# Moving the Winograd weight sums S1 and S3 from the Vector engine to accumulating DMAs on the GpSimd queue

A Trainium2 kernel in raw Bass, reviewed for correctness before it was run.

## The reference

~~~python
import math
import jax, jax.numpy as jnp
from jax import lax
import numpy as np
D_MODEL = 2048
BATCH = 1
SEQ = 512
DEPTH = 1
N_META = 16
W_A = D_MODEL
H_A = 16
HD_A = W_A // H_A
CONV_A = 4
LRU_C = 8.0
W_B = D_MODEL
CONV_B = 31
EPS = 1e-6
SPLIT_SIZES = (W_A, W_A, W_B, W_B, W_B, D_MODEL, D_MODEL)
N_IN = sum(SPLIT_SIZES)
SPLIT_IDX = tuple(int(v) for v in np.cumsum(SPLIT_SIZES)[:-1])
kernel_name = "hybrid_rglru_conformer_conv_block"
def rms_norm(x, g):
    xf = x.astype(jnp.float32)
    y = xf * lax.rsqrt(jnp.mean(xf * xf, axis=-1, keepdims=True) + EPS)
    return (y * g.astype(jnp.float32)).astype(x.dtype)
def layer_norm(x, g, b):
    xf = x.astype(jnp.float32)
    mu = jnp.mean(xf, axis=-1, keepdims=True)
    xc = xf - mu
    var = jnp.mean(xc * xc, axis=-1, keepdims=True)
    y = xc * lax.rsqrt(var + EPS) * g.astype(jnp.float32) + b.astype(jnp.float32)
    return y.astype(x.dtype)
def causal_depthwise_conv(x, w, b):
    k, c = w.shape
    out = lax.conv_general_dilated(
        x, w[:, None, :].astype(x.dtype), window_strides=(1,), padding=[(k - 1, 0)],
        dimension_numbers=("NWC", "WIO", "NWC"), feature_group_count=c)
    return out + b.astype(x.dtype)
def rg_lru(x, w_r, b_r, w_i, b_i, lam):
    bsz, t, c = x.shape
    xh = x.reshape(bsz, t, H_A, HD_A)
    r = jax.nn.sigmoid(jnp.einsum("bthi,hij->bthj", xh, w_r).reshape(bsz, t, c) + b_r)
    i = jax.nn.sigmoid(jnp.einsum("bthi,hij->bthj", xh, w_i).reshape(bsz, t, c) + b_i)
    log_a = -LRU_C * r.astype(jnp.float32) * jax.nn.softplus(-lam.astype(jnp.float32))
    a = jnp.exp(log_a)
    mult = jnp.sqrt(jnp.maximum(-jnp.expm1(2.0 * log_a), 0.0))
    u = mult * (i * x).astype(jnp.float32)
    def combine(left, right):
        a1, b1 = left
        a2, b2 = right
        return a1 * a2, a2 * b1 + b2
    _, h = lax.associative_scan(combine, (a, u), axis=1)
    return h.astype(x.dtype)
def setup_inputs(seed: int = 0) -> dict:
    key = jax.random.key(seed)
    ks = jax.random.split(key, 24)
    f32 = jnp.float32
    nrm = lambda k, shape, s: (jax.random.normal(k, shape, f32) * s).astype(f32)
    x = jax.random.normal(ks[0], (BATCH, SEQ, D_MODEL), f32)
    meta = nrm(ks[1], (N_META, D_MODEL), 1.0)
    norm_g = 1.0 + nrm(ks[2], (DEPTH, D_MODEL), 0.05)
    w_in = nrm(ks[3], (DEPTH, D_MODEL, N_IN), D_MODEL ** -0.5)
    conv_a_w = nrm(ks[4], (DEPTH, CONV_A, W_A), CONV_A ** -0.5)
    conv_a_b = nrm(ks[5], (DEPTH, W_A), 0.02)
    w_rg = nrm(ks[6], (DEPTH, H_A, HD_A, HD_A), HD_A ** -0.5)
    b_rg = nrm(ks[7], (DEPTH, W_A), 0.02)
    w_ig = nrm(ks[8], (DEPTH, H_A, HD_A, HD_A), HD_A ** -0.5)
    b_ig = nrm(ks[9], (DEPTH, W_A), 0.02)
    a_c = jax.random.uniform(ks[10], (DEPTH, W_A), f32, 0.9, 0.999)
    s = a_c ** (1.0 / LRU_C)
    lru_lambda = jnp.log(s) - jnp.log1p(-s)
    conv_b_w = nrm(ks[11], (DEPTH, CONV_B, W_B), CONV_B ** -0.5)
    conv_b_b = nrm(ks[12], (DEPTH, W_B), 0.02)
    ln_b_g = 1.0 + nrm(ks[13], (DEPTH, W_B), 0.05)
    ln_b_b = nrm(ks[14], (DEPTH, W_B), 0.02)
    w_proj_a = nrm(ks[15], (DEPTH, W_A, D_MODEL), W_A ** -0.5)
    w_proj_b = nrm(ks[16], (DEPTH, W_B, D_MODEL), W_B ** -0.5)
    w_out = nrm(ks[17], (DEPTH, D_MODEL, D_MODEL), D_MODEL ** -0.5)
    final_g = 1.0 + nrm(ks[18], (D_MODEL,), 0.05)
    return {"x": x, "meta": meta, "norm_g": norm_g, "w_in": w_in,
            "conv_a_w": conv_a_w, "conv_a_b": conv_a_b, "w_rg": w_rg, "b_rg": b_rg,
            "w_ig": w_ig, "b_ig": b_ig, "lru_lambda": lru_lambda,
            "conv_b_w": conv_b_w, "conv_b_b": conv_b_b, "ln_b_g": ln_b_g, "ln_b_b": ln_b_b,
            "w_proj_a": w_proj_a, "w_proj_b": w_proj_b, "w_out": w_out, "final_g": final_g}
def reference(x, meta, norm_g, w_in, conv_a_w, conv_a_b, w_rg, b_rg, w_ig, b_ig, lru_lambda,
              conv_b_w, conv_b_b, ln_b_g, ln_b_b, w_proj_a, w_proj_b, w_out, final_g):
    bsz = x.shape[0]
    meta_b = jnp.broadcast_to(meta.astype(x.dtype)[None], (bsz, N_META, x.shape[-1]))
    h = jnp.concatenate([meta_b, x], axis=1)
    for l in range(DEPTH):
        hn = rms_norm(h, norm_g[l])
        z = jnp.einsum("btd,dn->btn", hn, w_in[l])
        xa, sa, vb, gb, sb, ma, mb = jnp.split(z, SPLIT_IDX, axis=-1)
        ya = causal_depthwise_conv(xa, conv_a_w[l], conv_a_b[l])
        ya = rg_lru(ya, w_rg[l], b_rg[l], w_ig[l], b_ig[l], lru_lambda[l])
        ya = ya * jax.nn.silu(sa)
        pa = jnp.einsum("btc,cd->btd", ya, w_proj_a[l])
        yb = vb * jax.nn.sigmoid(gb)
        yb = causal_depthwise_conv(yb, conv_b_w[l], conv_b_b[l])
        yb = jax.nn.silu(layer_norm(yb, ln_b_g[l], ln_b_b[l])) * jax.nn.silu(sb)
        pb = jnp.einsum("btc,cd->btd", yb, w_proj_b[l])
        merged = jax.nn.sigmoid(ma) * pa + jax.nn.sigmoid(mb) * pb
        h = h + jnp.einsum("btd,de->bte", merged, w_out[l])
    out = rms_norm(h, final_g)
    return out[:, N_META:, :]
_drawn_inputs = setup_inputs
def setup_inputs(seed=0):
    import zlib
    import numpy as np
    out = dict(_drawn_inputs(seed))
    spreads = {}
    factors = {'norm_g': 2.763,
     'b_rg': 32.829,
     'b_ig': 26.697,
     'conv_b_b': 8.0,
     'ln_b_g': 4.932,
     'ln_b_b': 8.0}
    for name, (base, spread) in spreads.items():
        noise = np.random.default_rng([zlib.crc32(name.encode()), seed]).standard_normal(out[name].shape)
        drawn = base * np.exp(spread * noise) if base else spread * noise
        out[name] = __import__('jax').numpy.asarray(drawn.astype(out[name].dtype))
    for name, factor in factors.items():
        out[name] = (out[name] * factor).astype(out[name].dtype)
    return out
~~~

## The kernel before

This version passed the check below.

Parts that the change does not touch are left out, as marked.

~~~python
from contextlib import ExitStack
import concourse.bass as bass
from concourse import mybir
ALU = mybir.AluOpType
ACT = mybir.ActivationFunctionType
F32 = mybir.dt.float32
F32R = mybir.dt.float32r
ds = bass.ds
P = 128
EPS = 1e-6
LRU_C = 8.0
BODY = 16
RING = 2
NORM_G, CONV_A_B, B_R, B_I, LAMBDA, CONV_B_B, LN_G, LN_B = range(8)
CONV_A_W = 8
PER_BRANCH_BODY = 80
WARM_UP = 18
SERIES = 8
def plus(base, n):
    return base + n if n else base
def wait(engine, semaphore, value):
    if not (isinstance(value, int) and value <= 0):
# ... lines 23 to 37 left out
def hybrid_trunk(nc, x, x_channels, meta_channels, parameters, w_in, w_rg, w_ig, w_proj_a, w_proj_b, w_out,
                 final_g, kernel_a, kernel_b, conv_spill, gated_a_spill, out):
    D = x.shape[2]
    SEQ = x.shape[1]
    META = meta_channels.shape[2]
    T = META + SEQ
    HALF = T // 2
    HS = SEQ // 2
    KH = D // P // 2
    CT = D // P
    TT = SEQ // P
    KA, KB = kernel_a, kernel_b
    CONV_B_W = CONV_A_W + KA
    ROWS = CONV_B_W + KB
    DECAY, HALF_DECAY, COLS = ROWS, ROWS + 1, ROWS + 2
    PAIRS = CT // 2
    QUADS = CT // 4
    assert (CT, TT, w_in.shape[0]) == (16, 4, 1) and T % 4 == 0
    COL_XA, COL_SA, COL_VB, COL_GB, COL_SB, COL_MA, COL_MB = (n * D for n in range(7))
# ... lines 57 to 63 left out
    with ctx:
        def sb(name, shape, dt=F32):
            return ctx.enter_context(nc.sbuf_tensor(name, shape, dt))
        def sem(name):
            return ctx.enter_context(nc.semaphore(name))
# ... lines 69 to 113 left out
        with ExitStack() as branch_only:
            gate_hi, gate_lo = (branch_only.enter_context(nc.sbuf_tensor(n, [P, 2, 2, P], F32R))
                                for n in ("gate_hi", "gate_lo"))
            c_hi, c_lo = (branch_only.enter_context(nc.sbuf_tensor(n, [P, HALF], F32R)) for n in ("c_hi", "c_lo"))
        aux = sb("aux", [P, 3 * HS + 2 * SEQ])
        e1, u2, u3 = (aux[:, n * HS:(n + 1) * HS] for n in range(3))
        ln = aux[:, 3 * HS:].rearrange("p (t s) -> p t s", t=2)
        blocks = region[:, :].rearrange("p (b k n) -> p b k n", b=4, k=KH)
        sums3 = raw[:, :, :].rearrange("p s (k n) -> p s k n", k=KH)
        psum = ctx.enter_context(nc.psum_tensor("psum", [P, 8, 512], F32))
        sum_sq, rms, rstd = stats[:, 0:16], stats[:, 16:24], stats[:, 24:32]
# ... lines 125 to 136 left out
        raw_loaded = [sem(f"raw_loaded{s}") for s in range(RING)]
        hi_ready, lo_ready, multiplied = sem("hi_ready"), sem("lo_ready"), sem("multiplied")
        xa_copied, conv_a_done, c_hi_ready, c_lo_ready = (
            sem("xa_copied"), sem("conv_a_done"), sem("c_hi_ready"), sem("c_lo_ready"))
        gate_loaded, gate_hi_ready, gate_lo_ready = (
            sem("gate_loaded"), sem("gate_hi_ready"), sem("gate_lo_ready"))
        gates_multiplied, gates_read = sem("gates_multiplied"), sem("gates_read")
        sa_sigmoid, sa_silu, decay_ready, root_ready = (
            sem("sa_sigmoid"), sem("sa_silu"), sem("decay_ready"), sem("root_ready"))
        ya_ready, ya_spilled = sem("ya_ready"), sem("ya_spilled")
        t_summed, t_hi_ready, t_lo_ready = sem("t_summed"), sem("t_hi_ready"), sem("t_lo_ready")
        gb_sigmoid, vb_gated = sem("gb_sigmoid"), sem("vb_gated")
        conv_b_done, conv_b_spilled = sem("conv_b_done"), sem("conv_b_spilled")
        summed, mean_ready = sem("summed"), sem("mean_ready")
        total_cleared = sem("total_cleared")
        block_loaded = [sem(f"block_loaded{n}") for n in range(4)]
        s1_ready, s2_ready, s3_ready, s4_ready = (sem(f"s{n}_ready") for n in range(1, 5))
        e1_ready, u2_ready, u3_ready = sem("e1_ready"), sem("u2_ready"), sem("u3_ready")
        c11_ready, c12_ready, c21_ready, c22_ready = (sem(f"c{n}_ready") for n in (11, 12, 21, 22))
        o_gated, o_spilled = sem("o_gated"), [sem(f"o_spilled{n}") for n in range(2)]
        sb_silu, yb_ready = sem("sb_silu"), sem("yb_ready")
        ln_loaded, ln_centred, ln_squared = sem("ln_loaded"), sem("ln_centred"), sem("ln_squared")
        var_ready, std_ready, rstd_ready = sem("var_ready"), sem("std_ready"), sem("rstd_ready")
        ln_recentred, ln_scaled, ln_silu = sem("ln_recentred"), sem("ln_scaled"), sem("ln_silu")
        ya_loaded = [sem(f"ya_loaded{n}") for n in range(4)]
        ya_hi, ya_lo = sem("ya_hi"), sem("ya_lo")
        sig_loaded = [sem(f"sig_loaded{s}") for s in range(2)]
        m_ready, yb_loaded, yb_hi, yb_lo = sem("m_ready"), sem("yb_loaded"), sem("yb_hi"), sem("yb_lo")
        gated_b, merged_raw, merged_hi, merged_ready = (
            sem("gated_b"), sem("merged_raw"), sem("merged_hi"), sem("merged_ready"))
        g_loaded = sem("g_loaded")
        last_multiplied, gained = sem("last_multiplied"), sem("gained")
# ... lines 169 to 172 left out
        NORM_TILES = {5: range(0, 3), 6: range(3, 5), 8: range(5, 8), 9: range(8, 12), 10: range(12, CT)}
        LO_BY_DVE = 3
        STD, NV = 3, 3 * PAIRS - 3
        C0 = PAIRS * BODY
        W0 = C0 + 4 * STD
        A0 = W0 + 7 * NV
        B0 = A0 + 4 * PAIRS
        O0 = B0 + 4 * PAIRS
        W_COLS = (COL_MA, COL_MB, COL_SB)
        def w_column(w):
            return W_COLS[w // PAIRS] + 256 * (w % PAIRS)
        def slot(n):
            return (n - W0) % 4 if W0 <= n < A0 else (n - A0) % RING if n >= A0 else n % RING
        def raw_count(n):
            return n // RING + 1 if n < W0 else W0 // RING + (n - A0) // RING + 1
        def chunk_free(n):
            if W0 <= n < W0 + 4:
                return min(n, W0)
            if A0 <= n < A0 + RING:
                return max(k for k in range(W0, A0) if slot(k) == slot(n)) + 1
            return n + 1 - (4 if W0 <= n < A0 else RING)
        def winograd_operands(v):
            one, two = (blocks[:, 2 * (v % 2) + h] for h in range(2))
            a11, a21, a12, a22 = one[:, :, 0:P], one[:, :, P:], two[:, :, 0:P], two[:, :, P:]
            return a11, a21, a12, a22, sums3[:, v % 2]
        o_slots = wide[:, :].rearrange("p (s t n) -> p s t n", s=2, t=2)
        A11, S2, S1, S3, A12, A22, S4 = range(7)
        T_N1, T_T3, T_T4, T_T2 = range(4)
        LAST = D // 512 - 1
        spill = {n: nc.dram_tensor(f"{n}_spill", (CT, P, SEQ), F32, kind="Internal").ap() for n in ("ma", "mb")}
        spill["sb"] = conv_spill
        OUT_STREAM = [divmod(n - n // 4, 8) if n % 4 < 3 else (LAST, n // 4) for n in range(2 * BODY)]
# ... lines 205 to 207 left out
        def _(sp):
            def body(b, sources, x_too=False):
                for p, source in enumerate(sources):
                    if x_too and p < 4:
                        for n in (2 * p, 2 * p + 1):
                            sp.dma_start(channels[:, 2 * n:2 * n + 2, :], x_channels[:, 2 * n:2 * n + 2, :])\
                                .then_inc(x_loaded[n], 16)
                    wait(sp, lo_ready, plus(b * BODY, p + 1 - RING))
                    width = source.shape[2]
                    to = raw[:, p % RING, :].rearrange("p (k n) -> p k n", n=width)
                    sp.dma_start(to, source).then_inc(raw_loaded[p % RING], 16)
            def columns(view, start):
                return [view[:, 4 * q:4 * q + 4, ds(start, 256)] for q in range(4)]
            def branch_body(i, x_too=False):
                body(i, [c for col in (COL_XA, COL_SA, COL_GB, COL_VB)
                         for c in columns(w_in_v, plus(i * 256, col))], x_too)
            sp.dma_start(meta_x, meta_channels).then_inc(meta_loaded, 16)
            sp.dma_start(params[:, :, :], parameters).then_inc(params_loaded, 16)
            branch_body(0, x_too=True)
            with sp.Fori(1, PAIRS) as i:
                branch_body(i)
            def load_chunk(n, source):
                k = n if n < W0 else n - A0
                if A0 <= n < A0 + RING:
                    sp.wait_ge(lo_ready, W0 + 7 * (NV - 1 - (NV - 1 - k) % 2) + S3 + 1)
                else:
                    sp.wait_ge(lo_ready, n + 1 - RING)
                width = source.shape[2]
                sp.dma_start(raw[:, k % RING, :].rearrange("p (k n) -> p k n", n=width), source)\
                    .then_inc(raw_loaded[k % RING], 16)
            def load_blocks(v, h):
                if v < 2:
                    if v == 0:
                        sp.wait_ge(ya_ready, CT)
                    else:
                        sp.wait_ge(vb_gated, CT)
                        sp.wait_ge(conv_b_spilled, 16 * PAIRS)
                        sp.wait_ge(summed, CT)
                        sp.wait_ge(t_lo_ready, 2 * KH)
                elif h == 0:
                    sp.wait_ge(s4_ready, v - 1)
                else:
                    sp.wait_ge(lo_ready, W0 + 7 * (v - 1))
                b = 2 * (v % 2) + h
                sp.dma_start(blocks[:, b], w_in_v[:, KH * h:KH * (h + 1), ds(w_column(STD + v), 256)])\
                    .then_inc(block_loaded[b], 16)
            def load_ya(n):
                if n in (0, 2):
                    sp.wait_ge(s4_ready, NV - 1 + n // 2)
                else:
                    sp.wait_ge(lo_ready, W0 + 7 * (NV - 1 + n // 2))
                sp.wait_ge(ya_spilled, 16 * PAIRS)
                r = ya_tile(4 * n)
                sp.dma_start(channels[:, r:r + 4], gated_a_spill[4 * n:4 * n + 4].rearrange("t p s -> p t s"))\
                    .then_inc(ya_loaded[n], 16)
            for n in range(C0, W0):
                load_chunk(n, w_in_v[:, 4 * (n % 4):4 * (n % 4) + 4, ds(w_column((n - C0) // 4), 256)])
                if n == C0 + 4:
                    load_blocks(0, 0)
                    load_blocks(0, 1)
            for v in range(1, NV):
                load_blocks(v, 0)
                load_blocks(v, 1)
            load_ya(0)
            load_ya(1)
            for m in range(8 * PAIRS):
                n = A0 + m
                i, g = (m // 4) % PAIRS, m % 4
                load_chunk(n, (w_pa_v if n < B0 else w_pb_v)[:, 4 * g:4 * g + 4, 256 * i:256 * i + 256])
                if m == 1:
                    load_ya(2)
                    load_ya(3)
            for i, (n, g) in enumerate(OUT_STREAM):
                load_chunk(O0 + i, w_out_v[:, 2 * g:2 * g + 2, n * 512:(n + 1) * 512])
            for t in range(TT):
                for h in range(2):
                    sp.wait_ge(out_ready[h], t + 1)
                    sp.dma_start(out_v[t][:, h * D // 2:(h + 1) * D // 2], tokens[:, t, h * D // 2:(h + 1) * D // 2])\
                        .then_inc(out_stored, 16)
            sp.wait_ge(out_stored, 16 * 2 * TT)
        @block.gpsimd
        def _(pool):
            pool.memset(average[:, :], 1.0 / D).then_inc(average_ready, 1)
            def load_gates(i):
                wait(pool, gate_lo_ready, i)
                for g, w in enumerate((w_rg, w_ig)):
                    pool.dma_start(gate_raw[:, g], w[0, ds(2 * i, 2)].rearrange("h p j -> p h j"))\
                        .then_inc(gate_loaded, 16)
            def spill_conv(i):
                pool.wait_ge(conv_b_done, 2 * i)
                pool.dma_start(conv_spill[ds(2 * i - 2, 2)].rearrange("t p s -> p t s"), conv_b)\
                    .then_inc(conv_b_spilled, 16)
            def spill_ya(i):
                pool.wait_ge(ya_ready, plus(2 * i, 2))
                pool.dma_start(gated_a_spill[ds(2 * i, 2)].rearrange("t p s -> p t s"), silu_sa)\
                    .then_inc(ya_spilled, 16)
            def spill_o(w):
                name, i = ("ma", "mb", "sb")[w // PAIRS], w % PAIRS
                if name == "sb":
                    pool.wait_ge(yb_ready, i + 1)
                else:
                    pool.wait_ge(o_gated, w + 1)
                    if w >= STD:
                        pool.wait_ge(c11_ready, w - STD + 1)
                pool.dma_start(spill[name][2 * i:2 * i + 2].rearrange("t p s -> p t s"), o_slots[:, w % 2])\
                    .then_inc(o_spilled[w % 2], 16)
            def load_ln(i):
                pool.dma_start(ln, conv_spill[2 * i:2 * i + 2].rearrange("t p s -> p t s")).then_inc(ln_loaded, 16)
            for j in range(1, CT):
                pool.wait_ge(x_squared, j + 1)
                wait(pool, x_summed, j - 1)
                pool.tensor_tensor(total[:, :], total[:, :], squares[:, j % 3, :], ALU.add).then_inc(x_summed, 1)
            pool.wait_ge(meta_lo, 1)
            load_gates(0)
            for j in range(LO_BY_DVE, CT):
                pool.wait_ge(norm_hi, j + 1)
                pool.tensor_tensor(x_lo[:, j, META:T], channels[:, j, :], x_hi[:, j, META:T].bitcast(F32),
                                   ALU.subtract).then_inc(norm_lo_pool, 1)
            with pool.Fori(1, PAIRS) as i:
                load_gates(i)
                spill_ya(i + -1)
                spill_conv(i)
            spill_ya(PAIRS - 1)
            spill_o(0)
            spill_o(1)
            spill_conv(PAIRS)
            spill_o(2)
            pool.wait_ge(conv_b_spilled, 16 * PAIRS)
            pool.wait_ge(gates_multiplied, 4 * PAIRS)
            for v in range(1, NV):
                w = STD + v
                if v <= PAIRS:
                    pool.wait_ge(summed, CT + 2 * (v - 1))
                    load_ln(v - 1)
                spill_o(w - 1)
                if w - 1 >= 2 * PAIRS - 1:
                    i = w - 2 * PAIRS
                    pool.wait_ge(yb_ready, i)
                    pool.wait_ge(summed, 2 * CT)
                    load_ln(i)
            spill_o(3 * PAIRS - 1)
            def load_sigmoid(name, i):
                s = i % 2
                if name == "ma" and i < 2:
                    pool.wait_ge(o_spilled[s], 16 * 3 * PAIRS // 2)
                elif name == "ma":
                    pool.wait_ge(m_ready, i - 1)
                elif i < 2:
                    pool.wait_ge(m_ready, PAIRS - 1 + i)
                else:
                    pool.wait_ge(merged_raw, 2 * i - 2)
                pool.dma_start(pairs[:, s], spill[name][2 * i:2 * i + 2].rearrange("t p s -> p t s"))\
# ... lines 360 to 376 left out
        def _(pe):
            def multiply(b, p, tiles, group, raw_x=False):
                n = plus(b * BODY, p)
                s = slot(n) if isinstance(n, int) else p % RING
                def passes(weights, parts):
                    for k in range(4):
# ... lines 383 to 394 left out
                passes(w_hi_v, (0, 1))
                pe.wait_ge(lo_ready, plus(n, 1))
                passes(w_lo_v, (0,)).then_inc(multiplied, 1)
            def natural(j):
# ... lines 399 to 405 left out
            def product(v, q, bank, operand, more):
# ... lines 407 to 416 left out
                passes(hi, (0, 1), not more, False)
                pe.wait_ge(lo_ready, n + 1)
                passes(lo, (0,), False, True).then_inc(multiplied, 1)
            def x_block(h, t):
# ... lines 421 to 423 left out
            def unit(v):
# ... lines 425 to 433 left out
                if v == 0:
                    pe.wait_ge(t_hi_ready, 2 * KH)
                    pe.wait_ge(t_lo_ready, 2 * KH)
                product(v, S2, b, t_block(T_T2), False)
                wait(pe, c12_ready, v - 1)
# ... lines 439 to 508 left out
            PA_BANKS = (0, 6, 2, 4)
            for i in range(PAIRS):
                if i == 0:
                    pe.wait_ge(c11_ready, NV - 1)
                    pe.wait_ge(c21_ready, NV - 1)
                elif i == 1:
                    pe.wait_ge(ln_scaled, PAIRS)
                elif i in (2, 3):
                    pe.wait_ge(c11_ready, NV)
                    pe.wait_ge(c12_ready, NV)
                else:
                    pe.wait_ge(m_ready, i - 3)
# ... lines 521 to 552 left out
            pe.wait_ge(hi_ready, O0 + len(OUT_STREAM))
            pe.wait_ge(lo_ready, O0 + len(OUT_STREAM))
            for t in range(TT):
                for j in range(CT):
# ... lines 557 to 562 left out
        def _(act):
# ... lines 564 to 687 left out
                        for t in range(2):
                            act.activation(sig_gb[:, t, :].rearrange("p (h n) -> p h n", h=2),
                                           psum[:, 2 * t:2 * t + 2, 0:HALF], ACT.Sigmoid).then_inc(gb_sigmoid, 1)
            def chunk_hi(n):
                act.wait_ge(raw_loaded[slot(n)], 16 * raw_count(n))
                act.wait_ge(multiplied, chunk_free(n))
                act.activation(w_hi[:, slot(n), :], raw[:, slot(n), :], ACT.Copy).then_inc(hi_ready, 1)
            def operand_hi(v, q):
                n = W0 + 7 * v + q
                a11, a21, a12, a22, s3 = winograd_operands(v)
                one, two = 2 * (v % 2), 2 * (v % 2) + 1
                if q == A11:
                    act.wait_ge(block_loaded[one], 16 * (v // 2 + 1))
                elif q in (A12, A22):
                    act.wait_ge(block_loaded[two], 16 * (v // 2 + 1))
                else:
                    act.wait_ge({S1: s1_ready, S2: s2_ready, S3: s3_ready, S4: s4_ready}[q], v + 1)
                act.wait_ge(multiplied, chunk_free(n))
                source = {A11: a11, S2: a11, S1: a21, S3: s3, A12: a12, A22: a22, S4: a12}[q]
                act.activation(cut_slots(slot(n))[0], source.rearrange("p (r h) n -> p r h n", h=2), ACT.Copy)\
                    .then_inc(hi_ready, 1)
            def gate_std(w):
                act.wait_ge(multiplied, C0 + 4 * w + 4)
                if w < 2:
                    act.wait_ge(ya_spilled, 16 * PAIRS)
                    act.wait_ge(gate_lo_ready, PAIRS)
                    act.wait_ge(t_lo_ready, 2 * KH)
                else:
                    act.wait_ge(o_spilled[w % 2], 16)
                b = 3 * (w % 2)
                act.activation(o_slots[:, w % 2], psum[:, b:b + 2, :], ACT.Sigmoid).then_inc(o_gated, 1)
            def o_flat(w):
                return o_slots[:, w % 2].rearrange("p t n -> p (t n)")
            def gate_c11(v):
                w = STD + v
                act.wait_ge(multiplied, W0 + 7 * v + A12 + 1)
                act.wait_ge(o_spilled[w % 2], 16 * (w // 2))
                act.activation(o_flat(w)[:, 0:HS], psum[:, 3 * (w % 2), 0:HS],
                               ACT.Silu if w >= 2 * PAIRS else ACT.Sigmoid).then_inc(c11_ready, 1)
            def gate_rest(v):
                w = STD + v
                act.wait_ge(c22_ready, v + 1)
                act.wait_ge(c21_ready, v + 1)
                act.wait_ge(c12_ready, v + 1)
                rest = o_flat(w)[:, HS:]
                if w >= 2 * PAIRS:
                    act.activation(rest, rest, ACT.Silu).then_inc(sb_silu, 1)
                else:
                    act.activation(rest, rest, ACT.Sigmoid).then_inc(o_gated, 1)
            def copy_e1(v):
                act.wait_ge(multiplied, W0 + 7 * v + A11 + 1)
                wait(act, c21_ready, v)
                act.activation(e1, psum[:, 3 * ((STD + v) % 2), 0:HS], ACT.Copy).then_inc(e1_ready, 1)
            def square_ln(u):
                act.wait_ge(ln_centred, u + 1)
# ... lines 743 to 749 left out
            def ya_cut_hi(u):
                act.wait_ge(ya_loaded[u // 2], 16)
                if u % 2 == 0:
                    act.wait_ge(multiplied, W0 + 7 * (NV - 1) + (S2, S1, S3, A22)[u // 2] + 1)
                r, y = ya_tile(2 * u), y_tile(2 * u)
                act.activation(y_hi[:, y:y + 2, :], channels[:, r:r + 2, :], ACT.Copy).then_inc(ya_hi, 1)
# ... lines 756 to 856 left out
        def _(dve):
            steps = Steps(dve, dve_done)
            def cut_lo(b, p):
                dve.wait_ge(hi_ready, plus(b * BODY, p + 1))
                dve.tensor_tensor(w_lo[:, p % RING, :], raw[:, p % RING, :], w_hi[:, p % RING, :].bitcast(F32),
                                  ALU.subtract).then_inc(lo_ready, 1)
            def group_done(b, chunks):
                dve.wait_ge(multiplied, plus(b * BODY, chunks))
            TAPS = [0, 3, 3, 3, 3, 1, 1, 3, 2, 3, 2, 3, 3, 1, 0, 0]
# ... lines 866 to 884 left out
            def add_total(i):
                for t in range(2):
                    dve.wait_ge(conv_b_done, plus(2 * i, t - 1))
                    wait(dve, summed, plus(2 * i, t - 2))
                    dve.tensor_tensor(total[:, :], total[:, :], conv_b[:, t, :], ALU.add).then_inc(summed, 1)
            def t_sums(j):
                def half(view, h):
# ... lines 892 to 1009 left out
            def branch_end(i, taps):
                for p in range(12, BODY):
# ... lines 1012 to 1018 left out
                    if p == 14:
                        factor = []
                        for t in range(2):
                            dve.wait_ge(root_ready, plus(2 * i, t + 1))
                            steps.done(gated[t])
                            factor.append(steps(dve.scalar_tensor_tensor(
                                conv_a[:, t, :], decay[:, t, :], 1.0, rec[:, t, :], ALU.add, ALU.mult)))
                        for t in range(2):
                            steps.done(factor[t])
                            factor[t] = steps(dve.tensor_tensor(inp[:, t, :], inp[:, t, :], conv_a[:, t, :], ALU.mult))
                    if p == 15:
                        state = []
                        for t in range(2):
                            steps.done(factor[t])
                            state.append(steps(dve.tensor_tensor_scan(
                                rec[:, t, :], decay[:, t, :], inp[:, t, :], 0.0, ALU.mult, ALU.add)))
                        for t in range(2):
                            steps.done(state[t])
# ... lines 1037 to 1050 left out
                                      psum[:, 4 + 2 * t:6 + 2 * t, 0:HALF], ALU.mult).then_inc(vb_gated, 1)
            def channel(j):
                return channels[:, ds(j, 1), :].rearrange("p a s -> p (a s)")
            def chunk_lo(n):
                dve.wait_ge(hi_ready, n + 1)
                dve.tensor_tensor(w_lo[:, slot(n), :], raw[:, slot(n), :], w_hi[:, slot(n), :].bitcast(F32),
                                  ALU.subtract).then_inc(lo_ready, 1)
            def operand_lo(v, q):
                n = W0 + 7 * v + q
                a11, a21, a12, a22, s3 = winograd_operands(v)
                source = {A11: a11, S2: a11, S1: a21, S3: s3, A12: a12, A22: a22, S4: a12}[q]
                hi, lo = cut_slots(slot(n))
                dve.wait_ge(hi_ready, n + 1)
                dve.tensor_tensor(lo, source.rearrange("p (r h) n -> p r h n", h=2), hi.bitcast(F32), ALU.subtract)\
                    .then_inc(lo_ready, 1)
            def sum_s3(v):
                a11, a21, a12, a22, s3 = winograd_operands(v)
                dve.wait_ge(block_loaded[2 * (v % 2)], 16 * (v // 2 + 1))
                dve.tensor_tensor(s3, a11, a21, ALU.add).then_inc(s3_ready, 1)
            def sum_s1(v):
                a11, a21, a12, a22, s3 = winograd_operands(v)
                dve.wait_ge(block_loaded[2 * (v % 2) + 1], 16 * (v // 2 + 1))
                dve.tensor_tensor(a21, a21, a22, ALU.add).then_inc(s1_ready, 1)
            def sum_s2(v):
                a11, a21, a12, a22, s3 = winograd_operands(v)
                dve.wait_ge(s1_ready, v + 1)
                dve.tensor_tensor(a11, a11, a21, ALU.add).then_inc(s2_ready, 1)
            def sum_s4(v):
                a11, a21, a12, a22, s3 = winograd_operands(v)
                dve.wait_ge(s2_ready, v + 1)
                dve.tensor_tensor(a12, a12, a11, ALU.add).then_inc(s4_ready, 1)
            def bank(v, n):
                return psum[:, 3 * ((STD + v) % 2) + n, 0:HS]
            def quarter(v, row, t):
                return o_slots[:, (STD + v) % 2, row, t * HS:(t + 1) * HS]
            def read_u2(v):
                dve.wait_ge(multiplied, W0 + 7 * v + S2 + 1)
                dve.wait_ge(e1_ready, v + 1)
                dve.tensor_tensor(u2, e1, bank(v, 1), ALU.subtract).then_inc(u2_ready, 1)
            def read_c22(v):
                w = STD + v
                dve.wait_ge(multiplied, W0 + 7 * v + S3 + 1)
                dve.tensor_tensor(u3, bank(v, 1), e1, ALU.subtract).then_inc(u3_ready, 1)
                dve.wait_ge(u3_ready, v + 1)
                dve.wait_ge(o_spilled[w % 2], 16 * (w // 2))
                dve.tensor_tensor(quarter(v, 1, 1), u3, bank(v, 2), ALU.subtract).then_inc(c22_ready, 1)
            def read_c21(v):
                dve.wait_ge(multiplied, W0 + 7 * v + A22 + 1)
                dve.tensor_tensor(quarter(v, 1, 0), bank(v, 1), e1, ALU.subtract).then_inc(c21_ready, 1)
            def read_c12(v):
                dve.wait_ge(multiplied, W0 + 7 * v + S4 + 1)
                dve.wait_ge(u2_ready, v + 1)
                dve.tensor_tensor(quarter(v, 0, 1), u2, bank(v, 2), ALU.add).then_inc(c12_ready, 1)
            def mean_of(n):
                return psum[:, n:n + 1, :].broadcast_to([P, 2, SEQ])
# ... lines 1106 to 1108 left out
            def add_squares(u):
                dve.wait_ge(ln_squared, u + 1)
                for t in range(2):
                    dve.wait_ge(summed, CT + 2 * u + t)
                    dve.tensor_tensor(total[:, :], total[:, :], ln[:, t, :], ALU.add).then_inc(summed, 1)
            def centre(i):
                dve.wait_ge(ln_loaded, 16 * (PAIRS + i + 1))
# ... lines 1116 to 1119 left out
            def gate_yb(i):
                w = 2 * PAIRS + i
                dve.wait_ge(ln_silu, 2 * i + 2)
                dve.wait_ge(sb_silu, i + 1)
                dve.wait_ge(c11_ready, w - STD + 1)
                dve.tensor_tensor(o_slots[:, w % 2], o_slots[:, w % 2], ln, ALU.mult).then_inc(yb_ready, 1)
            def ya_cut_lo(u):
# ... lines 1127 to 1130 left out
            def unit(v):
                i = STD + v - 2 * PAIRS - 1
                if v:
                    read_c22(v - 1)
                operand_lo(v, A11)
                sum_s2(v)
                if 2 <= v <= PAIRS + 1:
                    add_squares(v - 2)
                operand_lo(v, S2)
                if v:
                    read_c21(v - 1)
                if i >= 0:
                    centre(i)
                operand_lo(v, S1)
                if v:
                    read_c12(v - 1)
                if i >= 0:
                    scale(i)
                operand_lo(v, S3)
                if 1 <= v <= PAIRS:
                    centre_for_variance(v - 1)
                operand_lo(v, A12)
                sum_s4(v)
                read_u2(v)
                operand_lo(v, A22)
                if v == 0:
                    dve.wait_ge(mean_ready, 1)
                    dve.memset(total[:, :], 0.0).then_inc(total_cleared, 1)
                    dve.wait_ge(total_cleared, 1)
                if v == PAIRS + 1:
                    dve.wait_ge(std_ready, 1)
                    dve.reciprocal(psum[:, 6, :], psum[:, 6, :]).then_inc(rstd_ready, 1)
                    dve.wait_ge(rstd_ready, 1)
                if v + 1 < NV:
                    sum_s3(v + 1)
                if i >= 0:
                    gate_yb(i)
                operand_lo(v, S4)
                if v + 1 < NV:
                    sum_s1(v + 1)
            def gate_pa(i):
                dve.wait_ge(multiplied, A0 + 4 * i + 4)
                dve.wait_ge(sig_loaded[i % 2], 16 * (i // 2 + 1))
                b = (0, 6, 2, 4)[i % 4]
                dve.tensor_tensor(channels[:, 2 * i:2 * i + 2, :], pairs[:, i % 2], psum[:, b:b + 2, :], ALU.mult)\
                    .then_inc(m_ready, 1)
            def yb_cut_lo(u):
                dve.wait_ge(yb_hi, u + 1)
                dve.tensor_tensor(x_lo[:, 2 * u:2 * u + 2, META:], ln, x_hi[:, 2 * u:2 * u + 2, META:].bitcast(F32),
                                  ALU.subtract).then_inc(yb_lo, 1)
            def merge(i):
                dve.wait_ge(multiplied, B0 + 4 * i + 4)
                dve.wait_ge(sig_loaded[i % 2], 16 * (PAIRS // 2 + i // 2 + 1))
                for t in range(2):
                    dve.tensor_tensor(pairs[:, i % 2, t, :], pairs[:, i % 2, t, :], psum[:, 2 * (i % 4) + t, :],
                                      ALU.mult).then_inc(gated_b, 1)
                for t in range(2):
                    dve.wait_ge(gated_b, 2 * i + t + 1)
                    dve.wait_ge(m_ready, i + 1)
                    dve.tensor_tensor(channels[:, 2 * i + t, :], channels[:, 2 * i + t, :], pairs[:, i % 2, t, :],
                                      ALU.add).then_inc(merged_raw, 1)
            def merged_cut_lo(i):
                dve.wait_ge(merged_hi, i + 1)
                dve.tensor_tensor(y_lo[:, 2 * i:2 * i + 2, :], channels[:, 2 * i:2 * i + 2, :],
                                  y_hi[:, 2 * i:2 * i + 2, :].bitcast(F32), ALU.subtract).then_inc(merged_ready, 1)
            def add_residual(n, t):
                rows = tokens[:, t, n * 512:(n + 1) * 512]
                dve.wait_ge(x_reloaded[t], 16)
                dve.tensor_tensor(rows, rows, psum[:, 4 * (n % 2) + t, :], ALU.add).then_inc(residual_added, 1)
            def apply_gain(n):
                dve.wait_ge(g_loaded, 16)
# ... lines 1202 to 1236 left out
            def decay_columns():
# ... lines 1238 to 1243 left out
                for n in range(SERIES - 2, 0, -1):
                    one_step(dve.scalar_tensor_tensor(series, series, 1.0 / (2 * n + 1), s2, ALU.add, ALU.mult))
                one_step(dve.scalar_tensor_tensor(series, series, 1.0, s, ALU.add, ALU.mult))
                one_step(dve.scalar_tensor_tensor(soft, series, 2.0, soft, ALU.mult, ALU.add))
                one_step(dve.tensor_scalar(half_soft, soft, LRU_C / 2, None, ALU.mult))
                one_step(dve.tensor_scalar(soft, soft, -LRU_C, None, ALU.mult))
            dve.memset(eps, EPS).then_inc(eps_ready, 1)
            dve.wait_ge(meta_squared, 1)
            dve.tensor_reduce(stats[:, 0:META], meta_squares.rearrange("p j m -> p m j"), mybir.AxisListType.X,
                              ALU.add).then_inc(meta_summed, 1)
            dve.wait_ge(params_loaded, 16)
            dve.wait_ge(meta_rms, 1)
# ... lines 1256 to 1267 left out
                assert steps.n == PER_BRANCH_BODY, steps.n
            steps.at(start + (PAIRS - 1) * PER_BRANCH_BODY)
            TAPS[:] = [2, 3, 3, 3, 3, 3, 3, 3, 3, 3, 2, 0]
            assert sum(TAPS) == KB
            taps = [None, None]
            for n in range(C0, W0):
                p = n - C0
                chunk_lo(n)
                if p == 0:
                    one_step(dve.tensor_copy(conv_cols[:, :, :], lru_cols[:, :, :]))
                    t_sums(KH - 1)
                conv_b_taps(PAIRS, p, taps)
                if p == 4:
                    t_lo_of(KH - 1)
                if p == 11:
                    sum_s3(0)
                    sum_s1(0)
                    add_total(PAIRS)
            for v in range(NV):
                unit(v)
            read_c22(NV - 1)
            for u in range(4):
                ya_cut_lo(u)
            for m in range(4 * PAIRS):
                chunk_lo(A0 + m)
                if m == 0:
                    read_c21(NV - 1)
                    for u in range(4, 8):
                        ya_cut_lo(u)
                if m == 1:
                    read_c12(NV - 1)
                if m == 2:
                    centre(PAIRS - 1)
# ... lines 1301 to 1315 left out
            for i, (n, g) in enumerate(OUT_STREAM):
                dve.wait_ge(hi_ready, O0 + i + 1)
                hi, lo = ((w[:, 2 * g:2 * g + 2, META:] for w in (x_hi, x_lo)) if n == LAST else
                          (w[:, g % RING, :].rearrange("p (k n) -> p k n", k=2) for w in (w_hi, w_lo)))
                dve.tensor_tensor(lo, raw[:, i % RING, :].rearrange("p (k n) -> p k n", k=2), hi.bitcast(F32),
                                  ALU.subtract).then_inc(lo_ready, 1)
                if (n, g) == (0, 1):
                    merge(PAIRS - 1)
# ... lines 1324 to 1348 left out
def kernel(x, meta, norm_g, w_in, conv_a_w, conv_a_b, w_rg, b_rg, w_ig, b_ig, lru_lambda, conv_b_w, conv_b_b,
# ... lines 1350 to 1363 left out
    for name, value in inputs.items():
        a = np.ascontiguousarray(value)
        arrays[f"in_{name}"] = a
        args.append(nc.dram_tensor(f"in_{name}", a.shape, mybir.dt.from_np(a.dtype), kind="ExternalInput").ap())
    args += [conv_a_w.shape[1], conv_b_w.shape[1]]
    for name in ("conv_b_spill", "gated_a_spill"):
        args.append(nc.dram_tensor(name, (d // P, P, seq), F32, kind="Internal").ap())
    args.append(nc.dram_tensor("out_0", x.shape, F32, kind="ExternalOutput").ap())
# ... lines 1372 to 1375 left out
~~~

## The change

The change takes two of the four weight additions of each Winograd unit off the Vector engine. S1 is formed by a GpSimd DMA that adds the a22 block from DRAM onto a21 in SBUF. S3 is formed by loading a21 into the free `raw` ring slot and adding a11 from DRAM onto it. The loads are issued one unit ahead, so that the sums are ready when the operand splits need them.

~~~diff
--- before.py
+++ after.py
@@ -149,9 +149,10 @@
         conv_b_done, conv_b_spilled = sem("conv_b_done"), sem("conv_b_spilled")
         summed, mean_ready = sem("summed"), sem("mean_ready")
         total_cleared = sem("total_cleared")
         block_loaded = [sem(f"block_loaded{n}") for n in range(4)]
-        s1_ready, s2_ready, s3_ready, s4_ready = (sem(f"s{n}_ready") for n in range(1, 5))
+        s1_summed, s2_ready, s3_loaded, s3_summed, s4_ready = (
+            sem("s1_summed"), sem("s2_ready"), sem("s3_loaded"), sem("s3_summed"), sem("s4_ready"))
         e1_ready, u2_ready, u3_ready = sem("e1_ready"), sem("u2_ready"), sem("u3_ready")
         c11_ready, c12_ready, c21_ready, c22_ready = (sem(f"c{n}_ready") for n in (11, 12, 21, 22))
         o_gated, o_spilled = sem("o_gated"), [sem(f"o_spilled{n}") for n in range(2)]
         sb_silu, yb_ready = sem("sb_silu"), sem("yb_ready")
@@ -250,8 +251,11 @@
                     sp.wait_ge(lo_ready, W0 + 7 * (v - 1))
                 b = 2 * (v % 2) + h
                 sp.dma_start(blocks[:, b], w_in_v[:, KH * h:KH * (h + 1), ds(w_column(STD + v), 256)])\
                     .then_inc(block_loaded[b], 16)
+            def load_s3(v):
+                sp.wait_ge(lo_ready, W0 + v - 1 if v < 2 else W0 + 7 * (v - 2) + S3 + 1)
+                sp.dma_start(sums3[:, v % 2], w_in_v[:, 0:KH, ds(w_column(STD + v) + P, P)]).then_inc(s3_loaded, 16)
             def load_ya(n):
                 if n in (0, 2):
                     sp.wait_ge(s4_ready, NV - 1 + n // 2)
                 else:
@@ -264,9 +268,11 @@
                 load_chunk(n, w_in_v[:, 4 * (n % 4):4 * (n % 4) + 4, ds(w_column((n - C0) // 4), 256)])
                 if n == C0 + 4:
                     load_blocks(0, 0)
                     load_blocks(0, 1)
+            load_s3(0)
             for v in range(1, NV):
+                load_s3(v)
                 load_blocks(v, 0)
                 load_blocks(v, 1)
             load_ya(0)
             load_ya(1)
@@ -310,8 +316,15 @@
                     if w >= STD:
                         pool.wait_ge(c11_ready, w - STD + 1)
                 pool.dma_start(spill[name][2 * i:2 * i + 2].rearrange("t p s -> p t s"), o_slots[:, w % 2])\
                     .then_inc(o_spilled[w % 2], 16)
+            def add_blocks(v):
+                pool.wait_ge(block_loaded[2 * (v % 2)], 16 * (v // 2 + 1))
+                pool.dma_start(blocks[:, 2 * (v % 2), :, P:], w_in_v[:, KH:, ds(w_column(STD + v) + P, P)],
+                               accum_op=ALU.add).then_inc(s1_summed, 16)
+                pool.wait_ge(s3_loaded, 16 * (v + 1))
+                pool.dma_start(sums3[:, v % 2], w_in_v[:, 0:KH, ds(w_column(STD + v), P)],
+                               accum_op=ALU.add).then_inc(s3_summed, 16)
             def load_ln(i):
                 pool.dma_start(ln, conv_spill[2 * i:2 * i + 2].rearrange("t p s -> p t s")).then_inc(ln_loaded, 16)
             for j in range(1, CT):
                 pool.wait_ge(x_squared, j + 1)
@@ -329,14 +342,18 @@
                 spill_conv(i)
             spill_ya(PAIRS - 1)
             spill_o(0)
             spill_o(1)
+            add_blocks(0)
             spill_conv(PAIRS)
+            add_blocks(1)
             spill_o(2)
             pool.wait_ge(conv_b_spilled, 16 * PAIRS)
             pool.wait_ge(gates_multiplied, 4 * PAIRS)
             for v in range(1, NV):
                 w = STD + v
+                if v + 1 < NV:
+                    add_blocks(v + 1)
                 if v <= PAIRS:
                     pool.wait_ge(summed, CT + 2 * (v - 1))
                     load_ln(v - 1)
                 spill_o(w - 1)
@@ -699,10 +716,12 @@
                 if q == A11:
                     act.wait_ge(block_loaded[one], 16 * (v // 2 + 1))
                 elif q in (A12, A22):
                     act.wait_ge(block_loaded[two], 16 * (v // 2 + 1))
+                elif q in (S1, S3):
+                    act.wait_ge(s1_summed if q == S1 else s3_summed, 16 * (v + 1))
                 else:
-                    act.wait_ge({S1: s1_ready, S2: s2_ready, S3: s3_ready, S4: s4_ready}[q], v + 1)
+                    act.wait_ge(s2_ready if q == S2 else s4_ready, v + 1)
                 act.wait_ge(multiplied, chunk_free(n))
                 source = {A11: a11, S2: a11, S1: a21, S3: s3, A12: a12, A22: a22, S4: a12}[q]
                 act.activation(cut_slots(slot(n))[0], source.rearrange("p (r h) n -> p r h n", h=2), ACT.Copy)\
                     .then_inc(hi_ready, 1)
@@ -1062,19 +1081,11 @@
                 hi, lo = cut_slots(slot(n))
                 dve.wait_ge(hi_ready, n + 1)
                 dve.tensor_tensor(lo, source.rearrange("p (r h) n -> p r h n", h=2), hi.bitcast(F32), ALU.subtract)\
                     .then_inc(lo_ready, 1)
-            def sum_s3(v):
-                a11, a21, a12, a22, s3 = winograd_operands(v)
-                dve.wait_ge(block_loaded[2 * (v % 2)], 16 * (v // 2 + 1))
-                dve.tensor_tensor(s3, a11, a21, ALU.add).then_inc(s3_ready, 1)
-            def sum_s1(v):
-                a11, a21, a12, a22, s3 = winograd_operands(v)
-                dve.wait_ge(block_loaded[2 * (v % 2) + 1], 16 * (v // 2 + 1))
-                dve.tensor_tensor(a21, a21, a22, ALU.add).then_inc(s1_ready, 1)
             def sum_s2(v):
                 a11, a21, a12, a22, s3 = winograd_operands(v)
-                dve.wait_ge(s1_ready, v + 1)
+                dve.wait_ge(s1_summed, 16 * (v + 1))
                 dve.tensor_tensor(a11, a11, a21, ALU.add).then_inc(s2_ready, 1)
             def sum_s4(v):
                 a11, a21, a12, a22, s3 = winograd_operands(v)
                 dve.wait_ge(s2_ready, v + 1)
@@ -1160,15 +1171,11 @@
                 if v == PAIRS + 1:
                     dve.wait_ge(std_ready, 1)
                     dve.reciprocal(psum[:, 6, :], psum[:, 6, :]).then_inc(rstd_ready, 1)
                     dve.wait_ge(rstd_ready, 1)
-                if v + 1 < NV:
-                    sum_s3(v + 1)
                 if i >= 0:
                     gate_yb(i)
                 operand_lo(v, S4)
-                if v + 1 < NV:
-                    sum_s1(v + 1)
             def gate_pa(i):
                 dve.wait_ge(multiplied, A0 + 4 * i + 4)
                 dve.wait_ge(sig_loaded[i % 2], 16 * (i // 2 + 1))
                 b = (0, 6, 2, 4)[i % 4]
@@ -1279,10 +1286,8 @@
                 conv_b_taps(PAIRS, p, taps)
                 if p == 4:
                     t_lo_of(KH - 1)
                 if p == 11:
-                    sum_s3(0)
-                    sum_s1(0)
                     add_total(PAIRS)
             for v in range(NV):
                 unit(v)
             read_c22(NV - 1)
~~~

## The check

The check is the build for the chip, then a run in the instruction-level simulator with its race detector on. The run must end, and the outputs must be finite and agree with the reference within bounds. The ways it can end:

A. it passes
B. a data race: two accesses to the same memory (SBUF, PSUM or DRAM) that nothing orders, a PSUM bank conflict among them
C. a semaphore race: a wait that different increments can meet, or an increment or clear that is not ordered with a wait and can change what the wait sees
D. deadlock or hang: instructions wait on each other for ever, whether the build finds the cycle, the simulator stops, or the run times out
E. NaN or inf turns up in an output or on the way
F. wrong values: finite, but they differ from the reference by more than the check allows
G. a read of memory that was never written or still holds another tile's data, or an access out of bounds
H. the build refuses the kernel: no space, an operand or instruction that the hardware rules do not allow, or a check of the builder such as low-precision accumulation
I. the chip stops the program with an error

## The review, before the run

Constants: PAIRS=8, STD=3, NV=21, KH=8, C0=128, W0=140, A0=287.

**Values and layout.** `blocks[:, 2 * (v % 2), :, P:]` is a21, and its DMA source `w_in_v[:, KH:, ds(w_column(STD + v) + P, P)]` is a22, so S1 = a21 + a22. `load_s3` fetches a21 and the accumulate adds a11, both with k in 0..7, so S3 = a11 + a21. Shapes agree at [128, 8, 128]. The operands are fp32, and GpSimd is the engine allowed to accumulate. S3 now takes a11 from DRAM, so the in-place `sum_s2` cannot disturb it. Safe.

**`raw` slots reused as `sums3`.** `load_s3(0)` waits for lo_ready 139 and `load_s3(1)` for 140. These are the last reads of slots 0 and 1, by chunks 138 and 139. For v≥2 the wait is `W0 + 7 * (v - 2) + S3 + 1`, the last read of the same slot. Safe.

**`blocks`.** The S1 accumulate waits for `block_loaded[2 * (v % 2)]`. The next load into that block waits for `s4_ready` at v-1, after every read of the old a11 and a21. The DVE's dropped wait on the second block is covered, because `operand_lo(v, A12)` waits on ACT's hi_ready, which follows `block_loaded[two]`. Safe.

**Deadlock.** `add_blocks(0)` needs `load_s3(0)`, hence chunk_lo(138). In the code shown, that does not depend on `spill_conv(PAIRS)`, which Pool now issues later. `add_blocks(1)` needs blocks (1,0), hence conv_b_spilled=128, which Pool has already issued. In trip v, `add_blocks(v + 1)` needs sum_s4(v-1) and operand_lo(v-1, S3). Unit v-1 uses the sums that Pool issued in trip v-2 and ln loads of trip v-1 at the latest. No cycle found. Each of the three semaphores gets 21 × 16 increments, so the totals match.

**The new DMA semaphores: least trust.** `s3_loaded`, `s1_summed` and `s3_summed` are single semaphores, and their waits use the running value `16 * (v + 1)`. That is sound only if the DMA of unit v has completed before the DMA of unit v+1 is issued.

- `s3_loaded`: SP issues `load_s3(0)` at lo_ready 139 and `load_s3(1)` at 140. Between the two lies only chunk_lo(139), which does not depend on the first transfer. Both loads can be in flight when Pool waits for 16. Increments from the second load can fill that count while part of slot 0 has not landed, and the accumulate then works on incomplete data.
- `load_s3(v + 1)` waits for operand_lo(v-1, S3), which says nothing about load v.
- `s1_summed`: `add_blocks(1)` waits for block_loaded[2]. That follows conv_b_spilled, summed and t_lo_ready. Later, `add_blocks(v + 1)` is ordered after sum_s4(v-1), hence after the accumulate of v-1 but not always that of v. Both ACT and `sum_s2` wait on this ambiguous count.
- `s3_summed`: orders are again proven at distance two, but not always between neighbours.

The Trainium skill's "DMA: Bandwidth & Descriptors" says that a DMA's 16 increments arrive as its engines finish. Two in-flight DMAs sharing a semaphore can therefore satisfy the earlier wait early, and the same queue does not order completions. The earlier code shown keeps to this rule: `raw_loaded` has RING semaphores, `block_loaded` four, `o_spilled` two, `ya_loaded` four and `x_loaded` one per transfer. Its single counters such as `ln_loaded` carry one DMA at a time or, like `out_stored`, are awaited as a total. The new counters run two deep and are not split by v % 2.

A race detector that does not take same-queue DMAs as completing in order should object to the first such wait, most likely `s3_loaded` ≥ 16 or `s1_summed` ≥ 16. If it assumes FIFO completion, the version should pass. The fault could also be reported as a data race on `raw`.

Chances: A 22%, B 9%, C 57%, D 4%, E 1%, F 2%, G 1%, H 3%, I 1%.

Forecast: C

## The result

The version failed with a semaphore race.

~~~text
SemaphoreRace: SP (I-258) increments semaphore 173:s3_loaded from 16 to 32 and is not ordered after Pool (I-725)'s wait for it >= 16, which can be met by SP (I-256) (incremented it to 16) and also by this update: on hardware the wait may pass after either.
~~~

## The repair

A later version passed the same check. Against the failing version:

~~~diff
--- before.py
+++ after.py
@@ -145,19 +145,20 @@
             sem("sa_sigmoid"), sem("sa_silu"), sem("decay_ready"), sem("root_ready"))
         ya_ready, ya_spilled = sem("ya_ready"), sem("ya_spilled")
         t_summed, t_hi_ready, t_lo_ready = sem("t_summed"), sem("t_hi_ready"), sem("t_lo_ready")
         gb_sigmoid, vb_gated = sem("gb_sigmoid"), sem("vb_gated")
         conv_b_done, conv_b_spilled = sem("conv_b_done"), sem("conv_b_spilled")
         summed, mean_ready = sem("summed"), sem("mean_ready")
         total_cleared = sem("total_cleared")
         block_loaded = [sem(f"block_loaded{n}") for n in range(4)]
         s1_summed, s2_ready, s3_loaded, s3_summed, s4_ready = (
-            sem("s1_summed"), sem("s2_ready"), sem("s3_loaded"), sem("s3_summed"), sem("s4_ready"))
+            [sem(f"s1_summed{n}") for n in range(2)], sem("s2_ready"), [sem(f"s3_loaded{n}") for n in range(2)],
+            [sem(f"s3_summed{n}") for n in range(2)], sem("s4_ready"))
         e1_ready, u2_ready, u3_ready = sem("e1_ready"), sem("u2_ready"), sem("u3_ready")
         c11_ready, c12_ready, c21_ready, c22_ready = (sem(f"c{n}_ready") for n in (11, 12, 21, 22))
         o_gated, o_spilled = sem("o_gated"), [sem(f"o_spilled{n}") for n in range(2)]
         sb_silu, yb_ready = sem("sb_silu"), sem("yb_ready")
         ln_loaded, ln_centred, ln_squared = sem("ln_loaded"), sem("ln_centred"), sem("ln_squared")
         var_ready, std_ready, rstd_ready = sem("var_ready"), sem("std_ready"), sem("rstd_ready")
         ln_recentred, ln_scaled, ln_silu = sem("ln_recentred"), sem("ln_scaled"), sem("ln_silu")
         ya_loaded = [sem(f"ya_loaded{n}") for n in range(4)]
         ya_hi, ya_lo = sem("ya_hi"), sem("ya_lo")
@@ -248,19 +249,19 @@
                 elif h == 0:
                     sp.wait_ge(s4_ready, v - 1)
                 else:
                     sp.wait_ge(lo_ready, W0 + 7 * (v - 1))
                 b = 2 * (v % 2) + h
                 sp.dma_start(blocks[:, b], w_in_v[:, KH * h:KH * (h + 1), ds(w_column(STD + v), 256)])\
                     .then_inc(block_loaded[b], 16)
             def load_s3(v):
                 sp.wait_ge(lo_ready, W0 + v - 1 if v < 2 else W0 + 7 * (v - 2) + S3 + 1)
-                sp.dma_start(sums3[:, v % 2], w_in_v[:, 0:KH, ds(w_column(STD + v) + P, P)]).then_inc(s3_loaded, 16)
+                sp.dma_start(sums3[:, v % 2], w_in_v[:, 0:KH, ds(w_column(STD + v) + P, P)]).then_inc(s3_loaded[v % 2], 16)
             def load_ya(n):
                 if n in (0, 2):
                     sp.wait_ge(s4_ready, NV - 1 + n // 2)
                 else:
                     sp.wait_ge(lo_ready, W0 + 7 * (NV - 1 + n // 2))
                 sp.wait_ge(ya_spilled, 16 * PAIRS)
                 r = ya_tile(4 * n)
                 sp.dma_start(channels[:, r:r + 4], gated_a_spill[4 * n:4 * n + 4].rearrange("t p s -> p t s"))\
                     .then_inc(ya_loaded[n], 16)
@@ -314,22 +315,22 @@
                 else:
                     pool.wait_ge(o_gated, w + 1)
                     if w >= STD:
                         pool.wait_ge(c11_ready, w - STD + 1)
                 pool.dma_start(spill[name][2 * i:2 * i + 2].rearrange("t p s -> p t s"), o_slots[:, w % 2])\
                     .then_inc(o_spilled[w % 2], 16)
             def add_blocks(v):
                 pool.wait_ge(block_loaded[2 * (v % 2)], 16 * (v // 2 + 1))
                 pool.dma_start(blocks[:, 2 * (v % 2), :, P:], w_in_v[:, KH:, ds(w_column(STD + v) + P, P)],
-                               accum_op=ALU.add).then_inc(s1_summed, 16)
-                pool.wait_ge(s3_loaded, 16 * (v + 1))
+                               accum_op=ALU.add).then_inc(s1_summed[v % 2], 16)
+                pool.wait_ge(s3_loaded[v % 2], 16 * (v // 2 + 1))
                 pool.dma_start(sums3[:, v % 2], w_in_v[:, 0:KH, ds(w_column(STD + v), P)],
-                               accum_op=ALU.add).then_inc(s3_summed, 16)
+                               accum_op=ALU.add).then_inc(s3_summed[v % 2], 16)
             def load_ln(i):
                 pool.dma_start(ln, conv_spill[2 * i:2 * i + 2].rearrange("t p s -> p t s")).then_inc(ln_loaded, 16)
             for j in range(1, CT):
                 pool.wait_ge(x_squared, j + 1)
                 wait(pool, x_summed, j - 1)
                 pool.tensor_tensor(total[:, :], total[:, :], squares[:, j % 3, :], ALU.add).then_inc(x_summed, 1)
             pool.wait_ge(meta_lo, 1)
             load_gates(0)
             for j in range(LO_BY_DVE, CT):
@@ -712,19 +713,19 @@
             def operand_hi(v, q):
                 n = W0 + 7 * v + q
                 a11, a21, a12, a22, s3 = winograd_operands(v)
                 one, two = 2 * (v % 2), 2 * (v % 2) + 1
                 if q == A11:
                     act.wait_ge(block_loaded[one], 16 * (v // 2 + 1))
                 elif q in (A12, A22):
                     act.wait_ge(block_loaded[two], 16 * (v // 2 + 1))
                 elif q in (S1, S3):
-                    act.wait_ge(s1_summed if q == S1 else s3_summed, 16 * (v + 1))
+                    act.wait_ge((s1_summed if q == S1 else s3_summed)[v % 2], 16 * (v // 2 + 1))
                 else:
                     act.wait_ge(s2_ready if q == S2 else s4_ready, v + 1)
                 act.wait_ge(multiplied, chunk_free(n))
                 source = {A11: a11, S2: a11, S1: a21, S3: s3, A12: a12, A22: a22, S4: a12}[q]
                 act.activation(cut_slots(slot(n))[0], source.rearrange("p (r h) n -> p r h n", h=2), ACT.Copy)\
                     .then_inc(hi_ready, 1)
             def gate_std(w):
                 act.wait_ge(multiplied, C0 + 4 * w + 4)
                 if w < 2:
@@ -1078,19 +1079,19 @@
                 n = W0 + 7 * v + q
                 a11, a21, a12, a22, s3 = winograd_operands(v)
                 source = {A11: a11, S2: a11, S1: a21, S3: s3, A12: a12, A22: a22, S4: a12}[q]
                 hi, lo = cut_slots(slot(n))
                 dve.wait_ge(hi_ready, n + 1)
                 dve.tensor_tensor(lo, source.rearrange("p (r h) n -> p r h n", h=2), hi.bitcast(F32), ALU.subtract)\
                     .then_inc(lo_ready, 1)
             def sum_s2(v):
                 a11, a21, a12, a22, s3 = winograd_operands(v)
-                dve.wait_ge(s1_summed, 16 * (v + 1))
+                dve.wait_ge(s1_summed[v % 2], 16 * (v // 2 + 1))
                 dve.tensor_tensor(a11, a11, a21, ALU.add).then_inc(s2_ready, 1)
             def sum_s4(v):
                 a11, a21, a12, a22, s3 = winograd_operands(v)
                 dve.wait_ge(s2_ready, v + 1)
                 dve.tensor_tensor(a12, a12, a11, ALU.add).then_inc(s4_ready, 1)
             def bank(v, n):
                 return psum[:, 3 * ((STD + v) % 2) + n, 0:HS]
             def quarter(v, row, t):
                 return o_slots[:, (STD + v) % 2, row, t * HS:(t + 1) * HS]
~~~

## Why

**The fault.** In `load_s3`, every unit's DMA ends in `.then_inc(s3_loaded, 16)`, on one semaphore. In `add_blocks`, Pool waits for unit v with `pool.wait_ge(s3_loaded, 16 * (v + 1))`. Such a running count identifies unit v's load only if the load of unit v+1 cannot increment until that wait has passed or the load of unit v has completed. Nothing provides that order.

**The message.** SP calls `load_s3(0)` before its block loop, and the first trip of that loop, v=1, begins with `load_s3(1)`. The first call increments `s3_loaded` to 16 and the second from 16 to 32. By those values, I-256 is `load_s3(0)` and I-258 is `load_s3(1)`. A wait for 16 is the one in `add_blocks(0)`, so that is I-725.

The SP waits are `W0 + v - 1`, that is lo_ready 139 and 140. Between them DVE performs the `conv_b_taps` call of p=10 and `chunk_lo(139)`. The body of `conv_b_taps` is not shown, but the change adds no wait on a new semaphore to it; `chunk_lo(139)` waits for hi_ready 140 and not for any DMA of `add_blocks(0)`. `load_s3(1)` can therefore be in flight before Pool reaches its wait, or while Pool stands in it. Both loads were issued by SP, and the checker did not accept that as an order between the increments.

On later trips too, the next load is not ordered after Pool's wait for the one before. For v≥2, `load_s3(v)` waits for operand_lo(v-2, S3). That follows Pool's wait for load v-2, not its wait for load v-1.

**The other two counters.** `s1_summed` and `s3_summed` had the same form. The first accumulate of `add_blocks(1)` waits for block_loaded[2], which does not depend on `sum_s2(0)` or on ACT's split of S1 for unit 0. The second waits for `s3_loaded`, which does not depend on ACT's wait for `s3_summed`. The run stopped on `s3_loaded`, so whether the checker would have named these too is not shown.

**The repair.** All three become pairs indexed by `v % 2`, with waits of `16 * (v // 2 + 1)`. Two units that follow each other no longer share a counter, and units two apart are ordered by code that was already there:

- `s3_loaded[v % 2]`: `load_s3(v + 2)` waits for lo_ready W0 + 7v + 4, which is 144 for v=0. That is operand_lo(v, S3). It follows ACT's operand_hi(v, S3), which waits for the accumulate that Pool issued after its wait for load v.
- `s3_summed[v % 2]`: the accumulate of unit v+2 needs load v+2, which follows the same ACT wait.
- `s1_summed[v % 2]`: the accumulate of unit v+2 needs block (v+2, 0). SP loads that block after `s4_ready` reaches v+1, thus after `sum_s4(v)`. On DVE that comes after `sum_s2(v)`, and after operand_lo(v, A12), whose hi_ready count includes ACT's S1 split.

This is a cure and not a silencing: each wait can now be met only by its own unit's DMA. The version with all three pairs passed.

Every line of the repair serves this change. The `s3_loaded` lines remove the reported race. The other lines close the same gap in the two counters that the tool did not name. No run of a version that splits `s3_loaded` alone is shown.

## On a chip

Yes, it could do harm. The Trainium skill's "DMA: Bandwidth & Descriptors" says that two DMAs in flight on one semaphore can meet the earlier wait before the earlier data has all landed, which was observed on trn2 as stale partitions. Here the accumulate could read old `raw` bytes, or its result could be overwritten by the late load, giving wrong S3 values with no error; this kernel was not run on a chip.

## The review in hindsight

The forecast was right, and one of the two waits it named as most likely is the one that the tool reported. The deciding step was: "SP issues `load_s3(0)` at lo_ready 139 and `load_s3(1)` at 140. Between the two lies only chunk_lo(139), which does not depend on the first transfer." DVE also makes the `conv_b_taps` call of p=10 there, which does not change the conclusion. The review evaluated both waits with numbers and asked what lies between them, rather than stopping at matching totals of 21 × 16.

It also worked out that all three counters are ordered between units two apart. The repair relies on that fact when it splits them by `v % 2`.

It left 22% on a pass, for a detector that might take DMAs of one queue as completing in order. The page it cited says that one queue does not order completions, and the earlier code has a semaphore per slot in `raw_loaded`, `block_loaded` and `o_spilled`. Both pointed to less weight there.

## What to carry to other kernels

When work moves from a compute engine to DMAs, recheck each completion semaphore: a running count that served for one engine's in-order results need not serve for DMAs. For every wait at value N, find the DMA that makes the next increment and the chain that orders its issue after that wait or after the completion of the DMAs that the wait counts; being issued on the same queue is not such a chain. If order exists only between uses two apart, give each of the two slots its own semaphore and count by the slot.
